# A change to a kernel

A Trainium2 kernel in raw Bass. Each change is traced through the code before it is run; then its result is given, and at the end why.

## The inputs

From the reference program:

~~~python
D_MODEL = 1024
BATCH = 1
SEQ = 256
DEPTH = 2
GRID_W = 64
CTX_LEN = 256
N_MIXERS = 2
N_ATTN_LAYERS = (DEPTH + N_MIXERS - 1) // N_MIXERS
N_RET_LAYERS = DEPTH // N_MIXERS
HEAD_DIM = 64
N_HEADS = D_MODEL // HEAD_DIM
N_KV_HEADS = N_HEADS // 4
GQA_GROUP = N_HEADS // N_KV_HEADS
WINDOW = 128
ATTN_BLOCK = 128
ATTN_PROJ = (N_HEADS + 2 * N_KV_HEADS) * HEAD_DIM
RET_HEADS = D_MODEL // 256
RET_QK_DIM = D_MODEL // RET_HEADS
RET_V_DIM = 2 * D_MODEL // RET_HEADS
RET_VWIDTH = 2 * D_MODEL
RET_CHUNK = 128
RET_PROJ = 2 * D_MODEL + 2 * RET_VWIDTH
D_FF = -(-8 * D_MODEL // (3 * 256)) * 256
ROPE_BASE = 10000.0
EPS = 1e-6
NEG_INF = -1e30
CHUNK = 64
WIN_CHUNKS = WINDOW // CHUNK
BAND = (WIN_CHUNKS + 1) * CHUNK
ATTN_WIDTH = D_MODEL // 2
N_Q_HEADS = ATTN_WIDTH // HEAD_DIM
N_KV_HEADS_2 = N_Q_HEADS // 4
KV_WIDTH = N_KV_HEADS_2 * HEAD_DIM
LRU_WIDTH = D_MODEL
LRU_BLOCKS = 16
LRU_BLOCK = LRU_WIDTH // LRU_BLOCKS
CONV_WIDTH = 4
LRU_C = 8.0
N_MEM = 256
def setup_inputs(seed=0):
    out = dict(first_inputs(seed))
    for name, value in second_inputs(seed + 1).items():
        if name != "x":
            out[name + "_2"] = value
    return out
def setup_inputs(seed=0):
    import zlib
    import numpy as np
    out = dict(_drawn_inputs(seed))
    spreads = {}
    factors = {'norm1_g': 6.348,
     'norm2_g': 5.336,
     'attn_q_norm': 8.0,
     'attn_k_norm': 8.0,
     'attn_sink': 8.0,
     'ret_gn_g': 8.0,
     'gate_bias_2': 3.754,
     'attn_sinks_2': 200.0,
     'lru_ba_2': 64.0,
     'lru_bx_2': 200.0,
     'mem_norm_2': 8.0,
     'ffn1_norm_2': 8.0,
     'w_attn_out_2': 12.498,
     'conv_w_2': 7.709,
     'conv_b_2': 64.0,
     'lru_wa_2': 8.0,
     'lru_wx_2': 24.435,
     'lru_lambda_2': 8.0,
     'ffn2_norm_2': 8.0,
     'w_lru_out_2': 2.852}
    for name, (base, spread) in spreads.items():
        noise = np.random.default_rng([zlib.crc32(name.encode()), seed]).standard_normal(out[name].shape)
        drawn = base * np.exp(spread * noise) if base else spread * noise
        out[name] = jnp.asarray(drawn.astype(out[name].dtype))
    for name, factor in factors.items():
        out[name] = (out[name] * factor).astype(out[name].dtype)
    return out
~~~

## The kernel

This version passes the check below. Parts that the changes do not touch are left out, as marked.

~~~python
from contextlib import ExitStack
import numpy as np
import concourse.bass as bass
from concourse import mybir
F32 = mybir.dt.float32
F32R = mybir.dt.float32r
ALU = mybir.AluOpType
ACT = mybir.ActivationFunctionType
P = 128
D = 1024
DC = D // P
S = 256
FF = 2816
FC = FF // P
COLS = 256
KCH = 4
SLOTS = 4
LAG = 3
EPS = 1e-6
MASKED = -1e30
HEADS, HD, GROUP = 16, 64, 4
RH, RQ, RV = 4, 256, 512
WH = 8
# ... lines 24 to 28 left out
    tok = np.arange(S)
# ... lines 30 to 32 left out
        half = axis // 2
# ... lines 34 to 45 left out
    alibi = np.where((back >= 0) & (back <= 2), np.abs(q - k), -MASKED)
# ... lines 47 to 50 left out
        "slopes": np.tile(-(2.0 ** -np.arange(1.0, WH + 1)) * HD ** 0.5, (P, 1)),
# ... lines 52 to 66 left out
    def __init__(self, unit_chunks, ends, iters, acts_from=0):
        self.unit_chunks = unit_chunks
        self.ends = ends
        self.iters = iters
        self.body = len(unit_chunks)
# ... lines 72 to 80 left out
    def done(self, l=None):
        return self.taken(l, self.iters - 1, self.per - 1)
# ... lines 83 to 119 left out
X_START, X_MEM = 8, 12
# ... lines 121 to 133 left out
        name, it, p = side_unit(k)
# ... lines 135 to 147 left out
GATE_B, CONV_W, FFN1_N, MIX_N, CONV_B, BA, BX, LAM, MEM_N, FFN2_N, CUR = 0, 24, 56, 64, 72, 80, 88, 96, 104, 112, 120
PRM_DMAS = 2 * 10 + 3 + 4 + 3
NORM2, FINAL_N, GN_G, Q_N, K_N, PRM3 = 0, 16, 24, 40, 41, 42
def build(nc, a, out, const_at):
    J = JOBS
    st = ExitStack()
    with st:
        def sb(name, shape, dt=F32, on=st):
            return on.enter_context(nc.sbuf_tensor(name, shape, dt))
        def sem(name):
            return st.enter_context(nc.semaphore(name))
# ... lines 159 to 164 left out
        rows = sb("rows", [P, 2 * D])
        prm = sb("prm", [P, 4, P])
# ... lines 167 to 169 left out
        ident = sb("ident", [P, P])
        ones = sb("ones", [P, P])
        alibi = sb("alibi", [P, 2 * S])
        nomask = sb("nomask", [P, S])
        sel = sb("sel", [P, 2])
        slopes = sb("slopes", [P, WH])
        c_parts = sb("c_parts", [P, DC, 4], F32R)
        c_act = sb("c_act", [P, 16])
        std = sb("std", [P, S])
        rstd = sb("rstd", [P, S])
        act_buf = sb("act_buf", [P, 2, 2 * S])
        eps = sb("eps", [P, 1])
# ... lines 182 to 195 left out
        gstd = sb("gstd", [P, 2])
        def arena(*parts):
# ... lines 198 to 206 stand in the diff
            ("sd_b", [P, 2, 2 * S], F32), ("rot_b", [P, 2, 2, S], F32),
            ("headsum", [P, 10, 20], F32), ("headback", [P, 10, P], F32), ("partner", [P, P], F32), ("cos_a", [P, S], F32), ("sin_a", [P, S], F32))
        probs = arena(("p_skip", [P, 10 * 2 * S + 4 * 256 + 4 * 2 * S + 8 * S], F32), ("probs", [P, 4, 2 * S], F32))[1]
        r_q, r_k, r_v, r_g, cos_r, sin_r, swp, rot, r_d, r_p = arena(
            ("r_q", [P, DC, S], F32), ("r_k", [P, DC, 2 * S], F32), ("r_v", [P, 4, 2 * D], F32), ("r_g", [P, 16, S], F32),
# ... lines 212 to 225 left out
        nf_m = rows[:, 0:2 * D].rearrange("p (c t) -> p c t", t=S)
        z_hi = h_hi[:].rearrange("p c (u t) -> p (c u) t", u=2)
        z_lo = h_lo[:].rearrange("p c (u t) -> p (c u) t", u=2)
        acc = st.enter_context(nc.psum_tensor("acc", [P, 2, 2, 512], F32))
        wk = st.enter_context(nc.psum_tensor("wk", [P, 4, 512], F32))
# ... lines 231 to 237 left out
        acc_free = sem("acc_free")
        x_done = sem("x_done")
        in_x, in_c, in_m = sem("in_x"), sem("in_c"), sem("in_m")
        in_prm0, in_prm, in_const = sem("in_prm0"), sem("in_prm"), sem("in_const")
        in_attn, in_tabs, in_rope = sem("in_attn"), sem("in_tabs"), sem("in_rope")
        setup = sem("setup")
        prm_t, prm_ok = sem("prm_t"), sem("prm_ok")
# ... lines 245 to 247 left out
        ada_sum, mod_ok, gain_ok = sem("ada_sum"), sem("mod_ok"), sem("gain_ok")
        sq_ok = sem("sq_ok")
        ss_ok = sem("ss_ok")
        std_ok, rstd_ok = sem("std_ok"), sem("rstd_ok")
        nf_ok, nh_ok, h_ok = sem("nf_ok"), sem("nh_ok"), sem("h_ok")
# ... lines 253 to 257 left out
        hid_hi_ok, hid_ok = sem("hid_hi_ok"), sem("hid_ok")
# ... lines 259 to 266 left out
        sum2_ok, mg_ok, mgh_ok, mg_done = [sem(k) for k in ("sum2_ok", "mg_ok", "mgh_ok", "mg_done")]
        clear_ok, soft_ok, pad_ok, z_part = [sem(k) for k in ("clear_ok", "soft_ok", "pad_ok", "z_part")]
        fin_t, fin_ok, stored = sem("fin_t"), sem("fin_ok"), sem("stored")
        def const(name):
            o, n = const_at[name]
            return a["shape_constants"][:, o:o + n]
# ... lines 273 to 290 left out
        def groups_window():
            gs = []
            for h in range(WH):
                half = slice(64 * (h % 2), 64 * (h % 2) + 64)
                gs.append(dict(
                    q=[q_2[half, h // 2, r * P:(r + 1) * P] for r in range(2)], k=k_d[half, h // 4, :], nk=S,
                    mask=[bias2[:, h % 2, r * S:(r + 1) * S] for r in range(2)], bias=True, sink=sink_l[:, h:h + 1],
                    scale=HD ** -0.5, v=[v_2[:, t, 64 * (h // 4):64 * (h // 4) + 64] for t in range(2)],
# ... lines 299 to 301 left out
        def groups_memory():
            gs = []
            for h in range(MH):
                gs.append(dict(
                    q=[cq_2[:, h, r * P:(r + 1) * P] for r in range(2)], k=km[:, h, :], nk=S, mask=[nomask[:, :]] * 2,
                    sink=None, scale=P ** -0.5, v=[vm[:, t, P * h:P * h + P] for t in range(2)],
# ... lines 308 to 313 stand in the diff
            return ITEMS0 + l * (ITEMS_WIN + ITEMS_MEM), PAIRS0 + l * (PAIRS_WIN + PAIRS_MEM)
# ... lines 315 to 321 left out
        def _(sp):
            def stream(name, src, l=None):
                job = J[name]
                def one(it):
                    for p in range(job.body):
# ... lines 327 to 329 left out
                        dst = slot[:, 0:s.shape[1], :] if s.shape[2] == COLS else \
# ... lines 331 to 337 left out
            def plain(w, k_chunks, col0=0, n=None):
                per = -(-k_chunks // KCH)
                n = n or w.shape[-1]
                def src(l, it, p):
# ... lines 342 to 350 left out
                return src
            def gate_up(gate, up):
                def src(l, it, p):
                    b, u = divmod(p, 2)
# ... lines 355 to 360 stand in the diff
            sp.dma_start(prm_rows[112:128, 0, :], a["norm1_g"].rearrange("l (r f) -> (l r) f", f=P)).then_inc(in_prm0, 16)
            stream("ada0a", plain(a["ada_w"][0], DC, 0, 2 * D))
            wqkv = a["attn_w_qkv"][0]
            stream("q0", plain(wqkv, DC, 0, D))
            stream("kv0", plain(wqkv, DC, D, 512))
            stream("ada0b", plain(a["ada_w"][0], DC, 2 * D, 4 * D))
# ... lines 367 to 403 left out
            for r in range(2):
                sp.wait_ge(fin_ok, 2 * (r + 1))
                sp.dma_start(out[0, r * P:(r + 1) * P, :], rows[:, r * D:(r + 1) * D]).then_inc(stored, 16)
            sp.wait_ge(stored, 32)
        @block.gpsimd
        def _(pool):
# ... lines 410 to 419 stand in the diff
                                ("lru_ba_2", 8), ("lru_bx_2", 8), ("lru_lambda_2", 8), ("mem_norm_2", 8), ("ffn2_norm_2", 8)):
                    src = a[name][l].rearrange("w (r f) -> (w r) f", f=P) if name == "conv_w_2" else \
                        a[name][l].rearrange("(r f) -> r f", f=P)
                    pool.dma_start(prm_rows[at:at + n, 1 + l, :], src).then_inc(in_prm, 16)
                    at += n
            pool.dma_start(prm_rows[NORM2:NORM2 + 16, 3, :], a["norm2_g"].rearrange("l (r f) -> (l r) f", f=P)).then_inc(in_prm, 16)
            pool.dma_start(prm_rows[FINAL_N:FINAL_N + 8, 3, :], a["final_norm_2"].rearrange("(r f) -> r f", f=P)).then_inc(in_prm, 16)
            pool.dma_start(prm_rows[GN_G:GN_G + 16, 3, :], a["ret_gn_g"].rearrange("l (r f) -> (l r) f", f=P)).then_inc(in_prm, 16)
            for name, at in (("attn_q_norm", Q_N), ("attn_k_norm", K_N)):
                for half in range(2):
                    pool.dma_start(prm_rows[at:at + 1, 3, half * HD:(half + 1) * HD], a[name]).then_inc(in_prm, 16)
# ... lines 431 to 439 left out
            for n, name in enumerate(("ahead", "behind", "since")):
                pool.dma_start(rows[:, n * 512:(n + 1) * 512], const(name)).then_inc(in_tabs, 16)
            pool.wait_ge(acc_free, J["dn0"].done())
            for name, t in (("cos_r", cos_r), ("sin_r", sin_r)):
                pool.dma_start(t[:].rearrange("p c t -> p (c t)"), const(name)).then_inc(in_rope, 16)
            pool.wait_ge(d_ok, RH)
            tokens(rows, a["mem_2"], in_m)
            with pool.Fori(0, LAYERS2) as l:
                pool.wait_ge(acc_free, J["kvlru"].done(l))
                pool.tensor_tensor(GI[:], GI[:], XC[:], ALU.mult).then_inc(gx_ok, 1)
                for h in range(WH):
# ... lines 451 to 457 stand in the diff
                pool.tensor_tensor(XC[:], XR[:, :, 0:S], gy[:], ALU.mult).then_inc(lru_ok, 1)
# ... lines 459 to 461 left out
        def _(pe):
# ... lines 463 to 466 left out
            def product(name, l=None, hi=h_hi, lo=h_lo, tok=slice(0, S), rows_of=None, needs=None):
                job = J[name]
                per = job.body // job.per
                def one(it):
                    for p in range(job.body):
                        b, u = divmod(p, per)
                        if u == 0:
                            slot_free(job, l, it, b)
                        if needs and needs(u):
                            pe.wait_ge(*needs(u))
                        unit_ready(job, l, it, p)
                        nk, s, last = job.unit_chunks[p], p % SLOTS, u == per - 1
                        tokens_major = rows_of if not callable(rows_of) else rows_of(b)
                        if tokens_major:
                            for n, r in enumerate(tokens_major):
                                packed = len(tokens_major) > 2
                                o = acc[:, b % 2, n // 2, (n % 2) * S:(n % 2) * S + S] if packed else acc[:, b % 2, n, 0:S]
                                for k in range(nk):
                                    x = slice(r * P, (r + 1) * P)
                                    kk = u * KCH + k
                                    for i, (xs, ws) in enumerate(((hi, w_hi), (hi, w_lo), (lo, w_hi))):
                                        mm = pe.matmul(o, xs[:, kk, x], ws[:, s, k, :],
                                                       start=(u == 0 and k == 0 and i == 0 and not (packed and n % 2)),
                                                       stop=(last and k == nk - 1 and i == 2), skip_group_check=packed)
                        else:
                            t = tok if not callable(tok) else tok(b)
                            for cb in range(2):
                                o = acc[:, b % 2, cb, 0:t.stop - t.start]
                                for k in range(nk):
                                    kk = u * KCH + k
                                    c = slice(cb * P, (cb + 1) * P)
                                    for i, (ws, xs) in enumerate(((w_hi, hi), (w_hi, lo), (w_lo, hi))):
                                        mm = pe.matmul(o, ws[:, s, k, c], xs[:, kk, t],
                                                       start=(u == 0 and k == 0 and i == 0),
                                                       stop=(last and k == nk - 1 and i == 2))
                        mm.then_inc(units_used, 1)
                if job.iters == 1:
                    one(0)
                else:
                    with pe.Fori(0, job.iters) as it:
                        one(it)
            def modulation_unit(name, it, p):
                job = J[name]
                b, u = divmod(p, 2)
                if u == 0:
                    slot_free(job, None, it, b)
                unit_ready(job, None, it, p)
                for k in range(KCH):
                    for i, ws in enumerate((w_hi, w_lo)):
                        mm = pe.matmul(acc[0:4, b % 2, 0, 0:S], c_parts[:, u * KCH + k, :], ws[:, p % SLOTS, k, :],
                                       start=(u == 0 and k == 0 and i == 0), stop=(u == 1 and k == KCH - 1 and i == 1))
                mm.then_inc(units_used, 1)
            def turn_chunk(name, c, dst):
                job = J[name]
                b = (c - (16 if name == "ada0b" else 0)) // 2
                pe.wait_ge(acc_free, job.taken(None, b // job.per, b % job.per))
# ... lines 523 to 536 stand in the diff
                            mm = pe.transpose(dst[:, c, r * P:(r + 1) * P], src[:, f:f + P], ident[:, :])
                    mm.then_inc(turned, 1)
            def attention(which, groups, l=None, beside=None, turns={}):
# ... lines 540 to 542 left out
                for i in attn_steps(groups):
                    if i < len(items):
                        g, r = items[i]
                        G = groups[g]
# ... lines 547 to 550 left out
                    if 0 <= j < len(items):
                        g, r = items[j]
                        G = groups[g]
# ... lines 554 to 556 left out
                        for t in range(G["nk"] // P):
                            mm = pe.transpose(pt_ps[j % 2][:, t * P:(t + 1) * P], G["probs"][:, j % 4, t * P:(t + 1) * P], ident[:, :])
                        for n, (name, c) in enumerate(turns.get(j, [])):
                            mm = turn_chunk(name, c, pt_ps[j % 2][:, S + 2 * n:S + 2 * n + 2])
                        mm.then_inc(t_ok, 1)
                    g = group_at(i, O_LAG, groups)
                    if g is not None:
                        G = groups[g]
                        tiles = G["nk"] // P
# ... lines 566 to 568 left out
                        for t in range(tiles):
                            mm = pe.matmul(G["out"], G["v"][t], G["probs_t"][:, g % 2, t, :], start=(t == 0),
                                           stop=(t == tiles - 1), skip_group_check=True)
                        mm.then_inc(o_ok, 1)
                    if beside:
                        beside(i)
            def beside_first(i):
# ... lines 576 to 601 stand in the diff
            pe.wait_ge(in_attn, 96)
            for c in range(10):
                pe.wait_ge(hsq, c + 1)
                pe.matmul(wk[0:20, 0, :], headsum[:, c, :], sq_b[:, c % 2, :], start=(c == 0), stop=(c == 9)).then_inc(hss, 1)
# ... lines 606 to 621 left out
            pe.wait_ge(acc_free, J["kv0"].done())
            attention("first", groups_first(), None, beside_first, SIDE_TURNS)
            product("wo0", tok=both, needs=lambda u: (o_done, PAIRS0))
# ... lines 625 to 631 stand in the diff
            product("rk", tok=both, needs=lambda u: (h_ok, 8 * 6))
            product("rv", rows_of=range(4))
            product("rg")
            def scores(h):
                pe.wait_ge(rope_ok, 8)
                for kt in range(4):
                    if h and kt % 2 == 0:
                        pe.wait_ge(rp_ok, 2 * (h - 1) + kt // 2 + 1)
                    for d in range(2):
                        mm = pe.matmul(wk[:, kt // 2, (kt % 2) * S:(kt % 2) * S + S], r_k[:, 2 * h + d, kt * P:(kt + 1) * P],
# ... lines 642 to 654 left out
            def turn_y(h):
# ... lines 656 to 659 left out
                for r in range(2):
                    pe.wait_ge(y_ok, 2 * h + r + 1)
                    for c in range(4):
                        o = acc[:, 0, c // 2, (c % 2) * S + r * P:(c % 2) * S + (r + 1) * P]
                        mm = pe.transpose(o, r_y[:, r, c * P:(c + 1) * P], ident[:, :])
                mm.then_inc(yt_ok, 1)
# ... lines 666 to 669 left out
                values(h)
            turn_y(RH - 1)
# ... lines 672 to 680 stand in the diff
                n0 = NORMS1 + l * 4
# ... lines 682 to 688 stand in the diff
                product("xr", l, needs=lambda u: (h_ok, 8 * (NORMS1 + 2) + 4 * u + 4 + l * 32))
                product("yr", l)
                product("gates", l)
# ... lines 692 to 694 left out
                for p in range(2):
                    unit_ready(job, l, 0, p)
                    for cb in range(2):
                        for k in range(KCH):
                            for i, (ws, xs) in enumerate(((w_hi, h_hi), (w_hi, h_lo), (w_lo, h_hi))):
                                mm = pe.matmul(acc[:, cb, 0, 0:S], ws[:, p, k, cb * P:(cb + 1) * P], xs[:, p * KCH + k, 0:S],
# ... lines 701 to 703 left out
                for p in range(2, 4):
                    unit_ready(job, l, 0, p)
                    wh, wl = [w[:, p].rearrange("p k n -> p (k n)") for w in (w_hi, w_lo)]
                    for c in range(DC):
# ... lines 708 to 711 left out
                        for i, (w, x) in enumerate(((wh, h_hi), (wh, h_lo), (wl, h_hi))):
                            mm = pe.matmul(o, w[:, c * P:(c + 1) * P], x[:, c, mem], start=(i == 0), stop=(i == 2))
# ... lines 714 to 716 left out
                pe.wait_ge(acc_free, J["cq"].done(l))
                for r in range(2):
                    mm = pe.transpose(wk[:, 3, r * P:(r + 1) * P], v_T[:, r * P:(r + 1) * P], ident[:, :])
                mm.then_inc(vt_ok, 1)
                pe.wait_ge(v2_ok, 1 + l)
                attention("second", groups_window() + groups_memory(), l)
                _, pair0 = attn_base("second", l)
                product("attn_out", l, needs=lambda u: (o_done, pair0 + PAIRS_WIN + PAIRS_MEM))
# ... lines 725 to 734 stand in the diff
                for c in range(DC):
                    g = 2 * r + c // 4
                    mm = pe.transpose(wk[:, g, (c % 4) * P:(c % 4 + 1) * P] if g < 3 else acc[:, 0, 0, (c % 4) * P:(c % 4 + 1) * P],
                                      nf[:, c, r * P:(r + 1) * P], ident[:, :])
                    if c % 4 == 3:
                        mm.then_inc(fin_t, 1)
        @block.scalar
        def _(act):
# ... lines 743 to 747 left out
            def split_diag(job, l, p):
                act.wait_ge(load[p], job.loaded(l, 0, p))
                act.wait_ge(zero_ok, 1 + (p - 2) + l * 2)
                src = raw[:, p, 0:2, :].rearrange("p k n -> p (k n)").rearrange("p (c j) -> p c j", j=64)
# ... lines 752 to 769 left out
            def head(name, l=None, prev=None, prev_evac=None):
                for p in range(LAG):
                    step(name, None, l, 0, p)
                    if prev:
                        evacuate(prev, prev_evac, l, J[prev].iters - 1, J[prev].body + p - LAG)
            def rest(name, evac, l=None, table=None):
                job = J[name]
                if table:
                    act.preload_act_table(table)
                for p in range(LAG, job.body):
                    step(name, evac, l, 0, p)
                    evacuate(name, evac, l, 0, p - LAG)
                if job.iters > 1:
                    with act.Fori(1, job.iters) as it:
                        for p in range(job.body):
                            step(name, evac, l, it, p)
                            if p < LAG:
                                evacuate(name, evac, l, it - 1, job.body + p - LAG)
                            else:
                                evacuate(name, evac, l, it, p - LAG)
            def tail(prev, evac, l=None):
                for p in range(LAG):
                    evacuate(prev, evac, l, J[prev].iters - 1, J[prev].body + p - LAG)
            def squares(n, half, x_from):
# ... lines 794 to 804 stand in the diff
            def deviations(n, half, shift=None, split_out=True, layer=0):
# ... lines 806 to 812 stand in the diff
                        if shift is not None:
                            act.activation(h_hi[:, c, t], src[:, c, :], ACT.Identity, bias=mod[:, layer, shift * 8 + c, half:half + 1])\
                                .then_inc(nh_ok, 1)
                        else:
                            act.copy(h_hi[:, c, t], src[:, c, :]).then_inc(nh_ok, 1)
            def attention(which, groups, l=None, beside=None, turns={}):
# ... lines 819 to 822 left out
                for i in attn_steps(groups):
                    if beside:
                        beside(i)
                    if i < len(items):
                        g, r = items[i]
                        G = groups[g]
# ... lines 829 to 837 left out
                    if 0 <= j < len(items):
                        g, r = items[j]
                        G = groups[g]
# ... lines 841 to 919 left out
            def kvlru(l, it, b):
# ... lines 921 to 927 left out
                else:
                    dst, bias = (R, BA) if b < 4 else (GI, BX)
                    for c in range(4):
                        cc = 4 * (b % 2) + c
                        ins = act.activation(dst[:, cc, :], acc[:, b % 2, c // 2, (c % 2) * S:(c % 2) * S + S], ACT.Sigmoid,
                                             bias=cur[:, bias + cc:bias + cc + 1])
# ... lines 934 to 938 left out
            def mem_out(l, it, b):
# ... lines 940 to 958 stand in the diff
            act.preload_act_table(ACT.Sqrt)
# ... lines 960 to 965 left out
            act.activation(sd_b[0:20, 0, :], wk[0:20, 0, :], ACT.Sqrt, bias=eps[0:20, 0:1], scale=1.0 / HD).then_inc(hstd, 1)
# ... lines 967 to 973 left out
            attention("first", groups_first(), None, beside_first, SIDE_TURNS)
# ... lines 975 to 988 stand in the diff
            head("rv", None, "rk", rope(4, True))
# ... lines 990 to 993 left out
            def decays(h):
                act.wait_ge(dx_in, h + 1)
                act.activation(r_d[:, 0:2, :], r_d[:, 0:2, :], ACT.Exp).then_inc(dx_e, 1)
                act.activation(r_d[:, 2:4, :], since, ACT.Exp, scale=decay[:, 0, h:h + 1]).then_inc(dc_e, 1)
                if h:
                    act.wait_ge(z_done, h)
                act.activation(act_buf[:, 0, :].rearrange("p (m n) -> p m n", m=2), since, ACT.Exp,
                               scale=decay[:, 1, 4 + h:5 + h], bias=decay[:, 2, 4 + h:5 + h]).then_inc(dc_e, 1)
# ... lines 1002 to 1075 left out
        def _(dve):
# ... lines 1077 to 1100 left out
            def evacuate(name, evac, l, it, e):
                for b in ending(J[name], e):
                    if evac:
                        block_done(J[name], l, it, b)
                        evac(l, it, b)
            def head(name, l=None, prev=None, prev_evac=None):
                for p in range(LAG):
# ... lines 1108 to 1118 stand in the diff
                            step(name, l, it, p)
                            if p < LAG:
                                evacuate(name, evac, l, it - 1, job.body + p - LAG)
                            else:
                                evacuate(name, evac, l, it, p - LAG)
            def tail(prev, evac, l=None):
                for p in range(LAG):
# ... lines 1126 to 1132 stand in the diff
                def normed(c):
                    dve.scalar_tensor_tensor(nf_n[:, c, :], xT[:, c, t], gain_of(c), rstd[:], ALU.mult, ALU.mult).then_inc(nf_ok, 1)
                def low(c):
                    dve.wait_ge(nh_ok, n * 8 + c + 1)
                    if shift is not None:
                        dve.scalar_tensor_tensor(h_lo[:, c, t], nf_n[:, c, :], mod[:, layer, shift * 8 + c, half:half + 1], h_hi[:, c, t],
                                                 ALU.add, ALU.subtract).then_inc(h_ok, 1)
                    else:
                        dve.tensor_tensor(h_lo[:, c, t], nf_n[:, c, :], h_hi[:, c, t], ALU.subtract).then_inc(h_ok, 1)
                for c in range(DC):
                    normed(c)
                    if c and split_out:
                        low(c - 1)
                if split_out:
                    low(DC - 1)
            def attention(which, groups, l=None, beside=None):
# ... lines 1149 to 1151 left out
                for i in attn_steps(groups):
                    if i < len(items):
                        g, r = items[i]
                        G = groups[g]
# ... lines 1156 to 1171 left out
                    if 0 <= j < len(items):
                        g, r = items[j]
                        G = groups[g]
# ... lines 1175 to 1183 left out
                    if g is not None and groups[g]["last"]:
                        G = groups[g]
                        dve.wait_ge(o_hi_ok, pair0 + G["pair"] + 1)
                        dve.tensor_tensor(G["lo"], G["acc"], G["hi"], ALU.subtract).then_inc(o_done, 1)
# ... lines 1188 to 1233 left out
            def branch(i):
                job = J[("attn_out", "lru_out", "mem_out")[i]]
                def evac(l, it, b):
# ... lines 1237 to 1239 left out
                    if i:
# ... lines 1241 to 1244 left out
                        if i == 2:
                            dve.wait_ge(mgh_ok, 1 + b + l * 4)
                            dve.tensor_tensor(h_lo[:, 2 * b:2 * b + 2, S:2 * S], bb(0), h_hi[:, 2 * b:2 * b + 2, S:2 * S],
                                              ALU.subtract).then_inc(mg_done, 1)
                return evac
            def modulations(n, layer, src, c0, c1):
                dve.tensor_tensor(mod[:, layer, c0:c1, :], src, prm[:, 0, 48 * layer + c0:48 * layer + c1].unsqueeze(2)
                                  .broadcast_to((P, c1 - c0, 2)), ALU.add).then_inc(mod_ok, 1)
                dve.wait_ge(mod_ok, n)
                for k, norm_g in ((0, prm[:, 0, NORM1 + 8 * layer:NORM1 + 8 * layer + 8]), (1, prm[:, 3, NORM2 + 8 * layer:NORM2 + 8 * layer + 8])):
                    if c0 <= 8 + 24 * k < c1:
# ... lines 1256 to 1261 stand in the diff
            dve.memset(nomask[:], 0.0).then_inc(setup, 1)
            dve.memset(smx[:], 0.0).then_inc(lo_done, SLOTS)
            dve.memset(snm[:], 0.0).then_inc(units_used, SLOTS)
# ... lines 1265 to 1289 stand in the diff
                ins.then_inc(soft_ok, 1)
                n[0] += 1
# ... lines 1292 to 1305 left out
            dve.tensor_scalar(decay[:, 2, :], soft[:, 0:8], -2.0 * S, None, ALU.mult)
# ... lines 1307 to 1319 stand in the diff
            dve.wait_ge(hstd, 1)
            dve.reciprocal(sd_b[0:20, 0, :], sd_b[0:20, 0, :]).then_inc(hrec, 1)
            part_ps = [wk[:, 3], acc[:, 0, 1]]
# ... lines 1323 to 1406 left out
            norm(6, 0, gain_at(1, 1, 0), 3, layer=1)
            rest("gu1", gate_up("gu1", S, 11))
# ... lines 1409 to 1415 stand in the diff
                dve.tensor_copy(cur[:, CUR:CUR + 16], lam_s[:, bass.ds(l, 1)].rearrange("p o w c -> p (o w c)")).then_inc(cur_ok, 1)
# ... lines 1417 to 1514 left out
~~~

## The check

Each version is built for the chip and then run in the instruction-level simulator with its race detector on. The run must end, and the outputs must be finite and agree with the reference within bounds. A version can fail by a data race, a semaphore race, a deadlock, NaN or inf, wrong values, a read of memory that it has not written, or a refusal by the build. The simulator fills memory that was never written with NaN and refuses most reads of bytes that still belong to an earlier tile.

## Change 1, to the kernel above

~~~diff
--- before.py
+++ after.py
@@ -198,9 +198,9 @@
             with ExitStack() as on:
                 return [sb(n, s, d, on) for n, s, d in parts]
         hid_hi, hid_lo = arena(("hid_hi", [P, FC, 2 * S], F32R), ("hid_lo", [P, FC, 2 * S], F32R))
-        nf, rows_c, prm_rows, _, ada_s = arena(
-            ("nf", [P, DC, S], F32), ("rows_c", [P, 2 * D], F32), ("prm_rows", [P, 4, P], F32),
-            ("ada_skip", [P, 2 * FC * 2 * S - 6 * D - 4 * D - 4 * P], F32), ("ada_s", [4, 6 * D], F32))
+        nf, nf_c, rows_c, prm_rows, _, ada_s = arena(
+            ("nf", [P, DC, S], F32), ("nf_c", [P, DC, S], F32), ("rows_c", [P, 2 * D], F32), ("prm_rows", [P, 4, P], F32),
+            ("ada_skip", [P, 2 * FC * 2 * S - 6 * D - 6 * D - 4 * P], F32), ("ada_s", [4, 6 * D], F32))
         (qk, v_tok, k_dup, probs_t, sq_b, sd_b, rot_b, headsum, headback, partner, cos_a, sin_a) = arena(
             ("qk", [P, 10, 2 * S], F32), ("v_tok", [P, 4, 256], F32), ("k_dup", [P, 4, 2 * S], F32),
             ("probs_t", [P, 2, 4, S], F32), ("sq_b", [P, 2, 2 * S], F32),
@@ -308,6 +308,10 @@
                     out=o_ps[h % 2][:, 0:S], pair=PAIRS_WIN + h, last=True, probs=probs2, probs_t=probs_t2, acc=o_ps[h % 2][:, 0:S],
                     hi=h_hi[:, 4 + h, 0:S], lo=h_lo[:, 4 + h, 0:S]))
             return gs
+        def normed_in(n, half):
+            return nf if not half else nf_c if isinstance(n, int) else nf_m
+        def norm_sums(n, half):
+            return wk[:, 2, 0:S] if half and isinstance(n, int) else wk[:, 3, 0:S]
         def attn_base(which, l):
             if which == "first":
                 return 0, 0
@@ -355,6 +359,7 @@
                     m = (gate, up)[b] if l is None else (gate, up)[b][l]
                     return chunks(m, u * KCH, KCH)[:, :, bass.ts(it, COLS)]
                 return src
+            sp.dma_start(ident[:, :], const("ident")).then_inc(in_prm0, 16)
             sp.dma_start(prm_rows[0:96, 0, :], a["ada_b"].rearrange("l (r f) -> (l r) f", f=P)).then_inc(in_prm0, 16)
             sp.dma_start(prm_rows[96:104, 0, :], a["c"].rearrange("l (r f) -> (l r) f", f=P)).then_inc(in_prm0, 16)
             sp.dma_start(prm_rows[104:112, 0, :], a["c_ctx"].rearrange("(r f) -> r f", f=P)).then_inc(in_prm0, 16)
@@ -410,10 +415,10 @@
             def tokens(dst, src, s):
                 for r in range(2):
                     pool.dma_start(dst[:, r * D:(r + 1) * D], src[0, r * P:(r + 1) * P, :]).then_inc(s, 16)
-            for name, t in (("ident", ident), ("ones", ones), ("alibi", alibi), ("sel", sel), ("slopes", slopes)):
-                pool.dma_start(t[:, :], const(name)).then_inc(in_const, 16)
             tokens(rows, a["x"], in_x)
             tokens(rows_c, a["ctx"], in_c)
+            for name, t in (("sel", sel), ("ones", ones), ("alibi", alibi), ("slopes", slopes)):
+                pool.dma_start(t[:, :], const(name)).then_inc(in_const, 16)
             for l in range(LAYERS2):
                 at = 0
                 for name, n in (("gate_bias_2", 24), ("conv_w_2", 32), ("ffn1_norm_2", 8), ("mix_norm_2", 8), ("conv_b_2", 8),
@@ -451,7 +456,7 @@
                     first, _ = attn_base("second", l)
                     if h >= 2:
                         pool.wait_ge(m_raw, first + 2 * (h - 2) + 2)
-                    pool.wait_ge(in_const, 16 * 5)
+                    pool.wait_ge(in_const, 16 * 4)
                     pool.tensor_tensor(bias2[:, h % 2, :], alibi[:, :], slopes[:, h:h + 1].broadcast_to((P, 2 * S)), ALU.mult)\
                         .then_inc(bias_ok, 1)
                 pool.wait_ge(scan_ok, 8 + l * 8)
@@ -523,14 +528,16 @@
                 return pe.matmul(dst, ada_s[0:4, c * P:(c + 1) * P], sel[0:4, :], start=True, stop=True)
             def norm(n, half):
                 pe.wait_ge(sq_ok, n + 1)
-                src = nf if not half or isinstance(n, int) else nf_m
+                src, dst = normed_in(n, half), norm_sums(n, half)
                 for c in range(DC):
-                    mm = pe.matmul(wk[:, 3, 0:S], ones[:, :], src[:, c, :], start=(c == 0), stop=(c == DC - 1))
+                    mm = pe.matmul(dst, ones[:, :], src[:, c, :], start=(c == 0), stop=(c == DC - 1))
                 mm.then_inc(ss_ok, 1)
-            def turn_in(src, s, bank0):
+            def turn_in(src, s, banks):
                 pe.wait_ge(s, 32)
                 for g in range(4):
-                    dst = (wk[:, g] if bank0 == 0 else acc[:, g // 2, g % 2]).rearrange("p (c t) -> p c t", c=2)
+                    if s is in_c:
+                        pe.wait_ge(x_done, g + 1)
+                    dst = banks[g].rearrange("p (c t) -> p c t", c=2)
                     for c in range(2):
                         for r in range(2):
                             f = r * D + (2 * g + c) * P
@@ -576,26 +583,31 @@
                 for k in range(SIDE_UNITS):
                     if side_step(k) + 2 == i:
                         modulation_unit(*side_unit(k))
-            pe.wait_ge(in_const, 16 * 5)
-            pe.wait_ge(in_prm0, 64)
-            pe.wait_ge(in_prm, 16 * PRM_DMAS)
-            pe.wait_ge(setup, 2)
-            for t, n in enumerate((P, CUR, CUR, PRM3)):
-                mm = pe.transpose(wk[:, 3, t * P:t * P + n], prm_rows[0:n, t, :], ident[0:n, 0:n])
-            mm.then_inc(prm_t, 1)
-            turn_in(rows, in_x, 1)
-            pe.wait_ge(x_done, 4)
-            turn_in(rows_c, in_c, 1)
-            pe.wait_ge(x_done, X_START)
+            pe.wait_ge(in_prm0, 16 * 5)
+            def turn_parameters(dst, tiles):
+                for t in tiles:
+                    n = (P, CUR, CUR, PRM3)[t]
+                    mm = pe.transpose(dst[:, t * P:t * P + n], prm_rows[0:n, t, :], ident[0:n, 0:n])
+                mm.then_inc(prm_t, 1)
+            turn_parameters(wk[:, 3], range(1))
             pe.wait_ge(c_lo_ok, 1)
-            with pe.Fori(0, J["ada0a"].iters) as it:
+            for p in range(J["ada0a"].body):
+                modulation_unit("ada0a", 0, p)
+            turn_in(rows, in_x, [wk[:, 0], wk[:, 1], wk[:, 2], acc[:, 0, 1]])
+            turn_in(rows_c, in_c, [wk[:, 0], wk[:, 1], wk[:, 2], acc[:, 0, 1]])
+            with pe.Fori(1, J["ada0a"].iters) as it:
                 for p in range(J["ada0a"].body):
                     modulation_unit("ada0a", it, p)
+            pe.wait_ge(in_const, 16 * 4)
+            pe.wait_ge(x_done, X_START)
             for c in range(16):
                 mm = turn_chunk("ada0a", c, wk[:, 2, 2 * c:2 * c + 2])
             mm.then_inc(ada_sum, 1)
             norm(0, 0)
+            pe.wait_ge(mod_ok, 1)
             norm(1, 1)
+            pe.wait_ge(in_prm, 16 * PRM_DMAS)
+            turn_parameters(wk[:, 0], range(1, 4))
             both = slice(0, 2 * S)
             product("q0", tok=both, needs=lambda u: (h_ok, 16))
             product("kv0", tok=both, rows_of=lambda b: range(4) if b else None)
@@ -625,7 +637,7 @@
             norm(2, 0)
             norm(3, 1)
             product("gu0", tok=both, needs=lambda u: (h_ok, 8 * 4))
-            product("dn0", hi=hid_hi, lo=hid_lo, tok=both, needs=lambda u: (hid_ok, 11))
+            product("dn0", hi=hid_hi, lo=hid_lo, tok=both, needs=lambda u: (hid_ok, min(2 * u + 2, 11)))
             norm(4, 0)
             norm(5, 1)
             product("rq", needs=lambda u: (h_ok, 8 * 4 + 4 * u + 4))
@@ -672,9 +684,9 @@
             product("rwo", hi=z_hi, lo=z_lo, needs=lambda u: (z_done, RH))
             norm(6, 0)
             product("gu1", needs=lambda u: (h_ok, 8 * 6 + 4 * u + 4))
-            product("dn1", hi=hid_hi, lo=hid_lo, needs=lambda u: (hid_ok, 22))
+            product("dn1", hi=hid_hi, lo=hid_lo, needs=lambda u: (hid_ok, 11 + min(2 * u + 2, 11)))
             pe.wait_ge(acc_free, J["dn1"].done())
-            turn_in(rows, in_m, 1)
+            turn_in(rows, in_m, [acc[:, g // 2, g % 2] for g in range(4)])
             pe.wait_ge(x_done, X_MEM)
             mem = slice(S, 2 * S)
             with pe.Fori(0, LAYERS2) as l:
@@ -682,7 +694,7 @@
                 norm(n0, 0)
                 product("gua", l, needs=lambda u: (h_ok, 8 * NORMS1 + 4 * u + 4 + l * 32))
                 norm(n0 + 1, 1)
-                product("dna", l, hi=hid_hi, lo=hid_lo, needs=lambda u: (hid_ok, 33 + l * 22))
+                product("dna", l, hi=hid_hi, lo=hid_lo, needs=lambda u: (hid_ok, 22 + min(2 * u + 2, 11) + l * 22))
                 product("memk", l, tok=mem, needs=lambda u: (h_ok, 8 * (NORMS1 + 2) + l * 32))
                 norm(n0 + 2, 0)
                 product("memv", l, rows_of=range(2, 4))
@@ -725,10 +737,10 @@
                 product("lru_out", l, tok=mem, needs=lambda u: (lru_done, 1 + l))
                 product("mem_out", l, hi=h_hi[:, 4:8, :], lo=h_lo[:, 4:8, :],
                         needs=None)
-                product("w_out", l, tok=mem, needs=lambda u: (mg_done, 4 + l * 4))
+                product("w_out", l, tok=mem, needs=lambda u: (mg_done, 2 * u + 2 + l * 4))
                 norm(n0 + 3, 0)
                 product("gub", l, needs=lambda u: (h_ok, 8 * (NORMS1 + 3) + 4 * u + 4 + l * 32))
-                product("dnb", l, hi=hid_hi, lo=hid_lo, needs=lambda u: (hid_ok, 44 + l * 22))
+                product("dnb", l, hi=hid_hi, lo=hid_lo, needs=lambda u: (hid_ok, 33 + min(2 * u + 2, 11) + l * 22))
             norm(NORM_LAST, 0)
             pe.wait_ge(nf_ok, 8 * (NORM_LAST + 1))
             for r in range(2):
@@ -794,11 +806,12 @@
                 t = slice(half * S, half * S + S)
                 act.preload_act_table(ACT.Sqrt)
                 act.wait_ge(*x_from)
-                if not (isinstance(n, int) and n == 0):
+                if isinstance(n, int) and half:
+                    if n > 1:
+                        act.wait_ge(h_ok, 8 * (n - 1))
+                elif not (isinstance(n, int) and n == 0):
                     act.wait_ge(h_ok, 8 * n)
                 act.activation(normed_in(n, half)[:], xT[:, :, t], ACT.Square).then_inc(sq_ok, 1)
-            def normed_in(n, half):
-                return nf if not half or isinstance(n, int) else nf_m
             def norm(n, half, x_from, shift=None, split_out=True, layer=0):
                 squares(n, half, x_from)
                 deviations(n, half, shift, split_out, layer)
@@ -806,7 +819,9 @@
                 t = slice(half * S, half * S + S)
                 src = normed_in(n, half)
                 act.wait_ge(ss_ok, n + 1)
-                act.activation(std[:], wk[:, 3, 0:S], ACT.Sqrt, bias=eps[:, 0:1], scale=1.0 / D).then_inc(std_ok, 1)
+                if not (isinstance(n, int) and n == 0):
+                    act.wait_ge(rstd_ok, n)
+                act.activation(std[:], norm_sums(n, half), ACT.Sqrt, bias=eps[:, 0:1], scale=1.0 / D).then_inc(std_ok, 1)
                 if split_out:
                     for c in range(DC):
                         act.wait_ge(nf_ok, n * 8 + c + 1)
@@ -940,19 +955,21 @@
                 act.wait_ge(mg_ok, 1 + b + l * 4)
                 act.copy(h_hi[:, 2 * b:2 * b + 2, S:2 * S], gates[:, 2 * b:2 * b + 2, :]).then_inc(mgh_ok, 1)
             act.wait_ge(setup, 2)
-            act.wait_ge(prm_ok, 3)
+            act.wait_ge(prm_ok, 1)
             act.activation(c_act[:], prm[:, 0, C_COL:C_COL + 16], ACT.Silu).then_inc(c_ok, 1)
             act.wait_ge(c_ok, 1)
             cc = c_act[:].rearrange("p (w k) -> p k w", w=2)
             act.copy(c_parts[:].rearrange("p k (w s) -> p k w s", s=2)[:, :, :, 0], cc).then_inc(c_hi_ok, 1)
             head("ada0a")
+            rest("ada0a", None)
+            head("q0", None, "ada0a", None)
+            squares(0, 0, (x_done, X_START))
+            squares(1, 1, (x_done, X_START))
+            deviations(0, 0, 0)
+            deviations(1, 1, 0)
+            rest("q0", q0)
             act.wait_ge(soft_v, 1)
             act.activation(soft_e[:], soft_t[:], ACT.Exp).then_inc(soft_a, 1)
-            rest("ada0a", None)
-            head("q0", None, "ada0a", None)
-            norm(0, 0, (x_done, X_START), 0)
-            norm(1, 1, (x_done, X_START), 0)
-            rest("q0", q0)
             head("kv0", None, "q0", q0)
             rest("kv0", kv0)
             tail("kv0", kv0)
@@ -975,14 +992,18 @@
             head("wo0")
             rest("wo0", None)
             head("gu0", None, "wo0", None)
-            norm(2, 0, (acc_free, J["wo0"].done()), 3)
-            norm(3, 1, (acc_free, J["wo0"].done()), 3)
+            squares(2, 0, (acc_free, J["wo0"].done()))
+            squares(3, 1, (acc_free, J["wo0"].done()))
+            deviations(2, 0, 3)
+            deviations(3, 1, 3)
             rest("gu0", gate_up("gu0", 2 * S, 0), None, ACT.Silu)
             head("dn0", None, "gu0", gate_up("gu0", 2 * S, 0))
             rest("dn0", None)
             head("rq", None, "dn0", None)
-            norm(4, 0, (acc_free, J["dn0"].done()), 0, layer=1)
-            norm(5, 1, (acc_free, J["dn0"].done()), 0, layer=1)
+            squares(4, 0, (acc_free, J["dn0"].done()))
+            squares(5, 1, (acc_free, J["dn0"].done()))
+            deviations(4, 0, 0, layer=1)
+            deviations(5, 1, 0, layer=1)
             rest("rq", rope(0, False))
             head("rk", None, "rq", rope(0, False))
             rest("rk", rope(4, True))
@@ -1108,11 +1129,13 @@
                     step(name, l, 0, p)
                     if prev:
                         evacuate(prev, prev_evac, l, J[prev].iters - 1, J[prev].body + p - LAG)
-            def rest(name, evac, l=None):
+            def rest(name, evac, l=None, between=None):
                 job = J[name]
                 for p in range(LAG, job.body):
                     step(name, l, 0, p)
                     evacuate(name, evac, l, 0, p - LAG)
+                if between:
+                    between()
                 if job.iters > 1:
                     with dve.Fori(1, job.iters) as it:
                         for p in range(job.body):
@@ -1126,7 +1149,7 @@
                     evacuate(prev, evac, l, J[prev].iters - 1, J[prev].body + p - LAG)
             def norm(n, half, gain_of, shift=None, split_out=True, layer=0):
                 t = slice(half * S, half * S + S)
-                nf_n = nf if not half or isinstance(n, int) else nf_m
+                nf_n = normed_in(n, half)
                 dve.wait_ge(std_ok, n + 1)
                 dve.reciprocal(rstd[:], std[:]).then_inc(rstd_ok, 1)
                 dve.wait_ge(rstd_ok, n + 1)
@@ -1256,6 +1279,10 @@
                         dve.scalar_tensor_tensor(gain[:, layer, k], mod[:, layer, 8 + 24 * k:16 + 24 * k, :], 1.0,
                                                  norm_g.unsqueeze(2).broadcast_to((P, DC, 2)), ALU.add, ALU.mult).then_inc(gain_ok, 1)
                 dve.wait_ge(gain_ok, (1, 2, 4)[n - 1])
+            def inputs():
+                banks = [wk[:, 0], wk[:, 1], wk[:, 2], acc[:, 0, 1]]
+                turned_in(0, 0, banks)
+                turned_in(4, 1, banks)
             def gain_at(layer, k, half):
                 return lambda c: gain[:, layer, k, c, half:half + 1]
             dve.memset(eps[:], EPS).then_inc(setup, 1)
@@ -1265,25 +1292,31 @@
             dve.memset(sden[:], 0.0).then_inc(acc_free, 2)
             dve.wait_ge(prm_t, 1)
             dve.tensor_copy(prm[:, 0, :], wk[:, 3, 0:P]).then_inc(prm_ok, 1)
-            dve.tensor_copy(prm[:, 1:3, 0:CUR], wk[:, 3, P:3 * P].rearrange("p (t n) -> p t n", t=2)[:, :, 0:CUR]).then_inc(prm_ok, 1)
-            dve.tensor_copy(prm[:, 3, 0:PRM3], wk[:, 3, 3 * P:3 * P + PRM3]).then_inc(prm_ok, 1)
-            def turned_in(n0, half):
+            def turned_in(n0, half, banks):
                 for g in range(4):
                     dve.wait_ge(turned, n0 + g + 1)
                     dve.tensor_copy(xT[:, 2 * g:2 * g + 2, half * S:(half + 1) * S],
-                                    acc[:, g // 2, g % 2].rearrange("p (c t) -> p c t", c=2)).then_inc(x_done, 1)
-            turned_in(0, 0)
-            turned_in(4, 1)
+                                    banks[g].rearrange("p (c t) -> p c t", c=2)).then_inc(x_done, 1)
             dve.wait_ge(c_hi_ok, 1)
             parts = c_parts[:].rearrange("p k (w s) -> p k w s", s=2)
             dve.tensor_tensor(parts[:, :, :, 1], c_act[:].rearrange("p (w k) -> p k w", w=2), parts[:, :, :, 0], ALU.subtract)\
                 .then_inc(c_lo_ok, 1)
+            head("ada0a")
+            rest("ada0a", ada, None, inputs)
+            head("q0", None, "ada0a", ada)
+            dve.wait_ge(ada_sum, 1)
+            modulations(1, 0, wk[:, 2, 0:32].rearrange("p (c w) -> p c w", w=2), 0, 16)
+            norm(0, 0, gain_at(0, 0, 0), 0)
+            norm(1, 1, gain_at(0, 0, 1), 0)
+            dve.wait_ge(prm_t, 2)
+            dve.tensor_copy(prm[:, 1:3, 0:CUR], wk[:, 0, P:3 * P].rearrange("p (t n) -> p t n", t=2)[:, :, 0:CUR]).then_inc(prm_ok, 1)
+            dve.tensor_copy(prm[:, 3, 0:PRM3], wk[:, 0, 3 * P:3 * P + PRM3]).then_inc(prm_ok, 1)
             dve.wait_ge(prm_ok, 3)
             dve.tensor_copy(soft_in[:, 8:24].rearrange("p (l n) -> p l n", l=2), prm[:, 1:3, LAM:LAM + 8]).then_inc(soft_ok, 1)
             dve.wait_ge(in_prm, 16 * PRM_DMAS)
             dve.wait_ge(soft_ok, 1)
             dve.scalar_tensor_tensor(soft_t[:], soft_in[:], -1.0, soft_in[:], ALU.mult, ALU.min).then_inc(soft_v, 1)
-            head("ada0a")
+            rest("q0", None)
             dve.wait_ge(soft_a, 1)
             n = [1]
             def chained(ins):
@@ -1307,13 +1340,6 @@
             lam = soft[:, 8:24].rearrange("p (l n) -> p l n", l=2)
             dve.tensor_scalar(lam_s[:, :, 0, :], lam, -8.0, None, ALU.mult)
             chained(dve.tensor_scalar(lam_s[:, :, 1, :], lam, -16.0, None, ALU.mult))
-            rest("ada0a", ada)
-            head("q0", None, "ada0a", ada)
-            dve.wait_ge(ada_sum, 1)
-            modulations(1, 0, wk[:, 2, 0:32].rearrange("p (c w) -> p c w", w=2), 0, 16)
-            norm(0, 0, gain_at(0, 0, 0), 0)
-            norm(1, 1, gain_at(0, 0, 1), 0)
-            rest("q0", None)
             head("kv0", None, "q0", None)
             rest("kv0", None)
             dve.wait_ge(in_attn, 96)
@@ -1409,7 +1435,7 @@
             head("dn1", None, "gu1", gate_up("gu1", S, 11))
             rest("dn1", residual(1, 5, False, 2))
             tail("dn1", residual(1, 5, False, 2))
-            turned_in(8, 1)
+            turned_in(8, 1, [acc[:, g // 2, g % 2] for g in range(4)])
             with dve.Fori(0, LAYERS2) as l:
                 n0 = NORMS1 + l * 4
                 dve.tensor_copy(cur[:, 0:CUR], prm[:, bass.ds(l + 1, 1), 0:CUR].rearrange("p o n -> p (o n)")).then_inc(cur_ok, 1)
~~~

### Trace

1. The diff, in order.
 - Arena: `nf_c` [P, DC, S] goes in after `nf`, and `ada_skip` shrinks.
 - `normed_in` and `norm_sums` become shared: int n with half 1 uses `nf_c` and wk bank 2.
 - SP loads `ident` under `in_prm0` (5 DMAs). Pool loads sel, ones, alibi, slopes under `in_const` (4), after the tokens.
 - PE: tile 0 of the parameters is turned first, then ada0a trip 0, then the inputs into wk 0, 1, 2 and acc[0,1], then trips 1 on. Parameter tiles 1 to 3 go to wk 0 after the norms.
 - PE waits: `hid_ok` and `mg_done` become per unit.
 - ACT: `squares` pairs are hoisted, an `rstd_ok` wait is added, `prm_ok` 3 becomes 1, and the Exp moves after q0.
 - DVE: `between=inputs`, and the prm copies and soft work move.

2. Arena bytes. In floats per partition, nf is 0–2048, nf_c 2048–4096, rows_c 4096–6144, prm_rows 6144–6656. `ada_skip` = 22528 − 12288 − 512 = 9728, ending at 16384; ada_s takes 6144 more, to 22528. The total equals hid (2·22·512) and ada_s has not moved. The attention arena puts headsum at 13312 and sin_a's end at 15432, so a table load there touches neither prm_rows nor ada_s.

3. Does prm_rows get overwritten before its late read? Its overlay is k_dup (6144–8192), a kv0-stage buffer. PE issues `turn_parameters(wk[:, 0], range(1, 4))` before q0 and kv0, and DVE waits `prm_t` 2 before it can reach `head("kv0")`. That closes it.

4. Constants. `in_prm0` gets ident, ada_b, c, c_ctx and norm1_g: 5·16 = 80, as waited. Rows 0–96, 96–104, 104–112, 112–128 fill tile 0 completely. `in_const` is 4·16 = 64, waited by PE before `sel` and `ones` and by Pool before alibi. Another waiter in the omitted lines cannot be seen. The removed `setup` wait covered eps and nomask, which PE does not read in these stages.

5. Is the startup a cycle? PE: tile 0, `prm_t` 1. DVE copies, `prm_ok` 1. ACT: Silu, `c_hi_ok`. DVE: `c_lo_ok`, then lo steps 0, 1, 2, and 3 in `rest`, then `inputs()`. PE's trip 0 needs only those splits and the two initial acc slots; then it turns rows. DVE's `turned` waits 1–4 raise `x_done` to 4. For rows_c, PE waits `x_done` g+1 before reusing bank g, and DVE takes 5–8. Then trip 1: DVE step 0 and the evacuation of trip 0's first block, which PE had finished. No cycle; the last trip ends in `head("q0", None, "ada0a", ada)`.

6. Banks there. Modulation writes acc[0:4, b%2, 0]; inputs use acc[:, 0, 1], another bank. wk 3 is copied by DVE before `c_lo_ok`. `turn_chunk` writes wk 2 after `x_done` 8, so the input copy out of wk 2 is over. `norm(1, 1)` rewrites wk 2; was `modulations` still reading? `pe.wait_ge(mod_ok, 1)` answers: the increment is on that reading instruction.

7. DVE reads prm[:, 0] in `modulations(1, ...)` without waiting `prm_ok` 3. The Trainium skill's VectorE page says the pipe drain does not make a same-engine read after write safe. Here DVE waited `c_hi_ok`, which ACT raises only after `prm_ok` 1, so the copy has completed. The first gain has k = 0 only (8 is in 0..16, 32 is not), so prm[:, 3] is not read yet.

8. ACT waits only `prm_ok` 1. Until `soft_v` it prints one read of prm, `C_COL` in tile 0. The q0 evacuation body is left out and is not guessed at. After `soft_v` tiles 1–3 are ordered, since DVE waits `prm_ok` 3 before it.

9. Does moving soft work hang? ACT: `rest("q0")`, wait `soft_v`. DVE raises `soft_v` before its own `rest("q0")`, then waits `soft_a`. ACT's q0 loop needs PE, which needs DVE's q0 splits, all issued before that wait. It ends on both sides.

10. Is wk 0 free for headsum's matmuls? PE issues them after kv0, whose units need DVE's kv0 splits, and those follow the `prm_ok` 3 wait after both copies.

11. Norm pairs. squares(0) writes nf and squares(1) writes nf_c, both after `x_done` 8. std for n = 1 would overwrite std 0; `act.wait_ge(rstd_ok, n)` holds it until reciprocal 0 is done. DVE overwrites nf_c after `std_ok` 2, hence after `ss_ok` 2. squares(3) waits h_ok 16, squares(5) h_ok 32: all earlier readers of nf_c are done. In the loops `rstd_ok` grows one per norm, so n is reachable for every n.

12. Overlays of nf_c later. qk: wo0 done precedes squares(3). hid: gu0 needs h_ok 32, so nf_c is finished before hid is written; dn0 done precedes squares(5). r_k (2048–6144): rk needs h_ok 48, i.e. norm 5 complete. r_q covers nf alone; rq's last unit needs h_ok 40, norm 4 complete. cos_r begins no earlier than 18432.

13. wk 2 for norms 3 and 5. PE waits sq_ok 4, which follows wo0's evacuation and so the attention and DVE's modulation reads. For norm 5, scores wait `rope_ok`, later than ACT's read.

14. Finer waits. FC = 22 gives u = 0..5; unit u reads chunks 4u..4u+3, two per block: 2, 4, …, 10, then min(12, 11) = 11. Bases 0, 11, 22 + 22l, 33 + 22l match the old totals 11, 22, 33, 44. The last unit reads only chunks 20 and 21. In w_out, `mg_done` b covers chunks 2b and 2b+1: u = 0 needs 2, u = 1 needs 4. Accumulator reuse is still held by `slot_free`.

15. Names and shapes. `inputs` is called after `turned_in` exists; `rest("ada0a", ada, None, inputs)` binds `between`. All banks passed are 512-wide; the third caller, for mem, passes the old acc list. The prm copy skips columns that no transpose wrote.

16. Weighing. The riskiest new access is norm 1's sum in wk 2 directly after the modulation columns, closed by `pe.wait_ge(mod_ok, 1)`; next is std reuse, closed by the `rstd_ok` wait. No printed line leaves a fault, so the version is expected to pass, with the omitted waits as the remaining doubt.

Verdict before the run: it passes the check (chance of passing: 82 in 100).

### Result

The version passed the check.

## Why change 1 passed

A near version failed with a data race:

~~~text
PsumBankConflict: PSUM bank conflict (core 0): PE WRITE(wk) and the earlier DVE READ(wk) both use PSUM bank 6, partitions 0-31, and nothing orders them: the earlier instruction is DVE instruction #43 and engine PE is only synchronized with DVE instructions through #42.
Prior Instruction I-12637 : DVE TensorTensor wait:S[ada_sum]>=1 out=[dt.float32@mod_set:[[192, 128], [1, 32]]] in=[dt.float32@wk_set+1024:[[2048, 128], [1, 32]], dt.float32@prm_set:[[512, 128], [1, 16], [0, 2]]] op=AluOpType.add  update:S[mod_ok]++1
[cut]
~~~

From that version to this one:

~~~diff
--- before.py
+++ after.py
@@ -605,4 +605,5 @@
             mm.then_inc(ada_sum, 1)
             norm(0, 0)
+            pe.wait_ge(mod_ok, 1)
             norm(1, 1)
             pe.wait_ge(in_prm, 16 * PRM_DMAS)
~~~

The easiest break is wk bank 2. `turn_chunk` writes the modulation columns to `wk[:, 2, 2 * c:2 * c + 2]`, DVE reads them in `modulations(1, 0, wk[:, 2, 0:32]...)`, and `norm_sums` now sends norm 1's sum to `wk[:, 2, 0:S]`. Before the change norm 1 summed in `wk[:, 3, 0:S]`.

Norm 1's other wait, `pe.wait_ge(sq_ok, n + 1)`, does not cover that read. ACT issues `squares(1, 1, (x_done, X_START))` straight after `squares(0, 0, ...)`, so `sq_ok` can reach 2 with the modulation add still pending. `pe.wait_ge(mod_ok, 1)` closes this, because `.then_inc(mod_ok, 1)` stands on the reading `tensor_tensor` itself.

The near version lacks only that wait. Its message names PE WRITE(wk) against DVE I-12637, a TensorTensor reading `wk_set+1024`, 32 columns, with `S[mod_ok]++1`: element 1024 is wk bank 2, the message's PSUM bank 6. PE was synchronized with DVE through #42 and the read is #43. The message, as cut here, does not print the writing instruction; likely it is norm 1's first matmul.

The rule, that two engines on one bank and quadrant must be ordered, is in the message and in the Trainium skill's PSUM page.

The trace in hindsight. The forecast was right. Step 6 decided it: it asked whether `modulations` was still reading when `norm(1, 1)` rewrites wk 2, and closed it with the `mod_ok` wait that separates the near version from this one. Step 16 ranked that access riskiest.

The recounts agree: ident makes `in_prm0` 5·16 = 80, and `squares(3)` and `squares(5)` wait `h_ok` 16 and 32.

Step 5 rests partly on the left-out job table: a body of 4 units for ada0a is assumed. Step 8 leaves the q0 evacuation open and step 4 leaves unseen `in_const` waiters open. The pass settles these for the simulator; a run on a chip is not run.

To carry over. When a sum is moved to a PSUM bank that another engine has just been reading, check that the writer waits for something that proves that very read complete, directly or through other engines; here the wait on the squares, which hoisting made independent of the modulation, did not order it.
